# A change to a kernel

A Trainium2 kernel in Tile. Each change is traced through the code before it is run; then its result is given, and at the end why.

## The inputs

From the reference program:

~~~python
D_MODEL = 1024
BATCH = 1
SEQ = 2048
DEPTH = 1
DEC_BATCH = 8
DEC_SEQ = 1
PAST_LEN = 2048
PAGE_SIZE = 128
SSM_WIDTH = D_MODEL
SSM_GROUP = 16
SSM_GROUPS = SSM_WIDTH // SSM_GROUP
SSM_STATE = 64
SSM_CHUNK = 128
N_HEADS = 16
HEAD_DIM = D_MODEL // N_HEADS
N_KV_HEADS = 4
KV_GROUP = N_HEADS // N_KV_HEADS
ATTN_WIDTH = N_HEADS * HEAD_DIM
KV_WIDTH = N_KV_HEADS * HEAD_DIM
WINDOW = 128
ATTN_BLOCK = WINDOW
N_BUCKETS = 32
MAX_DISTANCE = WINDOW
NEG_INF = -1e30
LN_EPS = 1e-5
DEEPNORM_ALPHA = (2 * DEPTH) ** 0.25
DEEPNORM_BETA = (8 * DEPTH) ** -0.25
SPLITS = (SSM_WIDTH, SSM_WIDTH, ATTN_WIDTH, KV_WIDTH, KV_WIDTH, ATTN_WIDTH, D_MODEL, D_MODEL)
D_IN = SSM_WIDTH * 2 + ATTN_WIDTH * 2 + KV_WIDTH * 2 + D_MODEL * 2
kernel_name = "hybrid_s5_swa_gated_decoder_step"
~~~

The reference program's inputs, by name, type and shape:

~~~text
x_prompt: float32 [1, 2048, 1024]
x_sample: float32 [8, 1, 1024]
c_prompt: float32 [1, 1024]
c_sample: float32 [8, 1024]
state_ssm_re: float32 [1, 8, 64, 64]
state_ssm_im: float32 [1, 8, 64, 64]
cache_swa_k: float32 [1, 8, 128, 4, 64]
cache_swa_v: float32 [1, 8, 128, 4, 64]
w_ada: float32 [1, 1024, 3072]
b_ada: float32 [1, 3072]
w_in: float32 [1, 1024, 6656]
ssm_lambda_re: float32 [1, 64, 64]
ssm_lambda_im: float32 [1, 64, 64]
ssm_log_delta: float32 [1, 64]
ssm_b_re: float32 [1, 64, 64, 16]
ssm_b_im: float32 [1, 64, 64, 16]
ssm_c_re: float32 [1, 64, 16, 64]
ssm_c_im: float32 [1, 64, 16, 64]
ssm_d: float32 [1, 1024]
w_glu: float32 [1, 1024, 1024]
b_glu: float32 [1, 1024]
attn_sinks: float32 [1, 16]
rel_bias: float32 [32, 16]
w_branch_s: float32 [1, 1024, 1024]
w_branch_a: float32 [1, 1024, 1024]
w_out: float32 [1, 1024, 1024]
ln_g: float32 [1, 1024]
ln_b: float32 [1, 1024]
~~~

## The kernel

This version passes the check below. Parts that the changes do not touch are left out, as marked.

~~~python
import math
from contextlib import ExitStack
import numpy as np
import concourse.bass as bass
import concourse.tile as tile
from concourse import mybir
F32 = mybir.dt.float32
F32R = mybir.dt.float32r
I32 = mybir.dt.int32
AF = mybir.ActivationFunctionType
OP = mybir.AluOpType
AX = mybir.AxisListType
PSUM = bass.MemoryType.PSUM
DRAM = bass.MemoryType.DRAM
D = 1024
T = 2048
NS = 8
KT = 8
ORD = (0, 3, 1, 4, 2)
G = 64
# ... lines 21 to 31 left out
class Trunk:
    def __init__(self, tc, I, O):
        self.tc, self.nc, self.I, self.O = tc, tc.nc, I, O
    def pool(self, es, name, bufs=1, space=None):
        kw = {"space": space} if space is not None else {}
        return es.enter_context(self.tc.tile_pool(name=name, bufs=bufs, reuse_waits="tile", **kw))
    def split_w(self, parts, st=None):
# ... lines 39 to 43 left out
        hi = self.wp.tile([128, KT, 128], F32R, name="whi")
        lo = self.wp.tile([128, KT, 128], F32R, name="wlo")
        nc.scalar.copy(hi, st)
        nc.vector.tensor_tensor(lo, st, hi, op=OP.subtract)
        return hi, lo
# ... lines 49 to 52 left out
        ps = self.gp.tile([128, 512], F32, name="acc")
# ... lines 54 to 58 left out
    def chunk_k(self, ps, W, X, c, k):
        (hi, lo), (xh, xl), n = W, X[c], CH[c][1]
        for i, (w, x) in enumerate(((hi, xh), (hi, xl), (lo, xh))):
            self.nc.tensor.matmul(ps[:, :n], w[:, k, :], x[:, k, :], start=(k == 0 and i == 0), stop=(k == KT - 1 and i == 2))
    def products(self, jobs, X, nxt=None, tick=None, first=ORD):
        for i, (parts, evac, begin, end) in enumerate(jobs):
# ... lines 65 to 68 left out
            for ci, c in enumerate(ORD if i else first):
# ... lines 70 to 85 left out
    def phase_in(self):
        nc, I = self.nc, self.I
        es = self.es
        self.cp = self.pool(es, "const")
        self.wp = self.pool(es, "wts", 2)
        self.dp = self.pool(es, "scr", 1, DRAM)
        self.ev = self.pool(es, "ev", 2)
        self.xA = self.pool(es, "xA")
        self.tes = ExitStack()
        cp, dp = self.pool(self.tes, "constA"), self.dp
        self.ident = cp.tile([128, 128], F32, name="ident")
        self.cT = cp.tile([128, KT, 9], F32, name="cT")
        self.dT = cp.tile([16, G], F32, name="dT")
        self.qs = cp.tile([128, 8, NS], F32, name="qs")
        self.ks = cp.tile([128, 2, NS], F32, name="ks")
        self.zas = cp.tile([128, 8, NS], F32, name="zas")
# ... lines 102 to 106 left out
        self.vD = dp.tile([T + NS, 256], F32, name="vD")
        self.gateD = dp.tile([9, D], F32, name="gateD")
        self.biasD = dp.tile([16, 128 * 384], F32, name="biasD")
        for nm in ("zs", "gs", "ga", "ys", "pa", "m"):
            setattr(self, nm + "D", [dp.tile([128, T + NS], F32, name=f"{nm}D{i}") for i in range(8)])
        for nm in ("za", "oz"):
            setattr(self, nm + "P", [dp.tile([4, 128, T + NS], F32, name=f"{nm}P{i}") for i in range(2)])
            setattr(self, nm + "D", [getattr(self, nm + "P")[m // 4][m % 4] for m in range(8)])
# ... lines 115 to 120 left out
        with ExitStack() as pes:
            p = self.pool(pes, "p0")
            pp = self.pool(pes, "p0ps", 1, PSUM)
# ... lines 124 to 126 left out
            nc.sync.dma_start(self.ident, I["c_ident"])
# ... lines 128 to 130 left out
            pt = pp.tile([128, KT, 9], F32, name="tr", bufs=4)
            for k in range(KT):
                nc.tensor.transpose(pt[:, k, :], c9[:, k * 128:(k + 1) * 128], self.ident[:9, :9])
            nc.vector.tensor_copy(self.cT, pt)
            c32 = p.tile([128, KT, 32], F32, name="c32")
            nc.gpsimd.memset(c32, 0.0)
            nc.scalar.copy(c32[:, :, :9], pt)
            bn = p.tile([16, 128], F32, name="bn")
            nc.sync.dma_start(bn, I["b_ada"][0, :2 * D].rearrange("(k p) -> k p", p=128))
            pt = pp.tile([128, 16], F32, name="tr", bufs=4)
            nc.tensor.transpose(pt, bn, self.ident[:16, :16])
            bT = p.tile([128, 16], F32, name="bT")
            nc.vector.tensor_copy(bT, pt)
            b1 = p.tile([128, KT], F32, name="b1")
            nc.vector.tensor_scalar(b1, bT[:, KT:], 1.0, None, op0=OP.add)
            pm = pp.tile([128, 4, 128], F32, name="pm")
# ... lines 147 to 155 left out
            def ada(k):
                for q in range(KT):
                    for e in range(2):
                        n = 2 * e + q % 2
                        nc.tensor.matmul(pm[32 * n:32 * n + 32, k % 4], c32[:, q], was[k // 2][:, k % 2, e, q],
                                         start=(q < 2), stop=(q >= KT - 2), tile_position=(0, 32 * n))
                md = p.tile([128, 128], F32, name="md", bufs=2)
                nc.scalar.copy(md, pm[:, k % 4])
                pt = pp.tile([128, 4, 32], F32, name="tr", bufs=4)
                nc.tensor.transpose(pt, md, self.ident)
                for o, b, e in ((sh, bT, 0), (sc, b1, 1)):
                    nc.vector.tensor_copy(o[:, k], pt[:, 2 * e, :9])
                    nc.vector.scalar_tensor_tensor(o[:, k], pt[:, 2 * e + 1, :9], b[:, k:k + 1], o[:, k], op0=OP.add, op1=OP.add)
# ... lines 169 to 173 left out
            for ci, c in enumerate(ORD + (None,)):
                if c is not None:
                    o, n = CH[c]
                    xh = self.xA.tile([128, KT, n], F32R, name=f"hh{c}", tag=f"xh{n}", bufs=3 if n == 512 else 1)
                    xl = self.xA.tile([128, KT, n], F32R, name=f"hl{c}", tag=f"xl{n}", bufs=3 if n == 512 else 1)
# ... lines 179 to 198 left out
                for k in range(KT):
                    if c is not None:
                        while len(pts) <= min(k + (2 if ci == 0 else 0), KT - 1):
                            pt = pp.tile([128, 512], F32, name="tr", bufs=4)
                            for t in range(nt):
                                nc.tensor.transpose(pt[:, t * 128:(t + 1) * 128], xs[t][:, len(pts) * 128:(len(pts) + 1) * 128],
                                                    self.ident)
                            pts.append(pt)
                        pt = pts[k]
# ... lines 208 to 210 left out
                        nc.scalar.activation(xh[:, k, :m], pt[:, :m], AF.Identity, bias=sh[:, k, 0:1], scale=sc[:, k, 0:1])
                        if k in (2, 5):
                            nc.scalar.activation(h[:, :m], pt[:, :m], AF.Identity, bias=sh[:, k, 0:1], scale=sc[:, k, 0:1])
                        else:
                            nc.vector.tensor_scalar(h[:, :m], pt[:, :m], sc[:, k, 0:1], sh[:, k, 0:1], op0=OP.mult, op1=OP.add)
                        (nc.gpsimd if k in (0, 3, 6) else nc.vector).tensor_tensor(xl[:, k, :m], h[:, :m], xh[:, k, :m],
                                                                                  op=OP.subtract)
# ... lines 218 to 223 left out
                if ci == 1:
                    self.early = self.ev.tile([128, 512], F32, name="early", tag="ev")
                    nc.scalar.copy(self.early, acc1)
                if c == 4:
                    x = p.tile([8, D], F32, name="x", bufs=8)
                    nc.sync.dma_start(x, I["x_sample"].rearrange("b s d -> (b s) d"))
                    pt = pp.tile([128, KT, 8], F32, name="tr", bufs=4)
                    for k in range(KT):
                        nc.tensor.transpose(pt[:, k, :], x[:, k * 128:(k + 1) * 128], self.ident[:8, :8])
                    h = p.tile([128, KT, 8], F32, name="hs")
                    nc.vector.tensor_tensor(h, pt, sc[:, :, 1:9], op=OP.mult)
                    nc.vector.tensor_tensor(h, h, sh[:, :, 1:9], op=OP.add)
                    nc.vector.tensor_copy(xh[:, :, 256:264], h)
                    nc.vector.tensor_tensor(xl[:, :, 256:264], h, xh[:, :, 256:264], op=OP.subtract)
# ... lines 238 to 241 left out
    def _cmul(self, eng, o, a, b, t1, t2):
        (orr, oi), (ar, ai), (br, bi) = o, a, b
        tt = eng.tensor_tensor
        tt(t1, ar, br, op=OP.mult)
        tt(t2, ai, bi, op=OP.mult)
        tt(orr, t1, t2, op=OP.subtract)
        tt(t1, ar, bi, op=OP.mult)
        tt(t2, ai, br, op=OP.mult)
        tt(oi, t1, t2, op=OP.add)
    def _exp(self, p, out, x):
# ... lines 252 to 256 left out
        v.tensor_scalar(kf, xc, 1.4426950408889634, MG + 127.0, op0=OP.mult, op1=OP.add)
        ti = p.tile([128, G], I32, name="e_i")
        v.tensor_scalar(ti, kf.bitcast(I32), 23, None, op0=OP.logical_shift_left)
        v.tensor_scalar(kf, kf, MG + 127.0, None, op0=OP.subtract)
        r = p.tile([128, G], F32, name="e_r")
        v.scalar_tensor_tensor(r, kf, -0.693359375, xc, op0=OP.mult, op1=OP.add)
        v.scalar_tensor_tensor(r, kf, 2.12194440e-4, r, op0=OP.mult, op1=OP.add)
        co = [1.0 / math.factorial(i) for i in range(8)]
        v.tensor_scalar(xc, r, co[7], co[6], op0=OP.mult, op1=OP.add)
        for i in range(5, -1, -1):
            v.tensor_tensor(xc, xc, r, op=OP.mult)
            v.tensor_scalar(xc, xc, co[i], None, op0=OP.add)
        v.tensor_tensor(out, xc, ti.bitcast(F32), op=OP.mult)
    def ssm_prep(self):
        nc, tc, I = self.nc, self.tc, self.I
        v = nc.vector
        p, pq, pp = self.prp, self.prp, self.sps
# ... lines 274 to 287 left out
        pl = pp.tile([128, 2, G], F32, name="tr")
        for s in range(2):
            nc.tensor.transpose(pl[:, s, :], nat[:, s].rearrange("g s p -> g (s p)"), self.ident[:64, :64])
        lr, li = small("lr"), small("li")
        v.tensor_copy(lr, pl[:, 0])
        v.tensor_copy(li, pl[:, 1])
        yield
        self._exp(p, dt, dt)
        yield
# ... lines 297 to 299 left out
        yield
# ... lines 301 to 303 left out
        v.tensor_scalar(kf, th, 1.0 / (2 * math.pi), MG, op0=OP.mult, op1=OP.add)
        v.tensor_scalar(kf, kf, MG, None, op0=OP.subtract)
# ... lines 306 to 308 left out
        for cc in (c1, c2, c3):
            v.scalar_tensor_tensor(th, kf, -cc, th, op0=OP.mult, op1=OP.add)
        v.tensor_scalar(th, th, -math.pi, math.pi, op0=OP.max, op1=OP.min)
        sn, hf, cs = small("sn"), small("hf"), small("cs")
        nc.scalar.activation(sn, th, AF.Sin)
        nc.scalar.activation(hf, th, AF.Sin, scale=0.5)
        v.tensor_tensor(cs, hf, hf, op=OP.mult)
        v.tensor_scalar(cs, cs, -2.0, 1.0, op0=OP.mult, op1=OP.add)
        ar, ai = small("ar"), small("ai")
        v.tensor_tensor(ar, mag, cs, op=OP.mult)
        v.tensor_tensor(ai, mag, sn, op=OP.mult)
        yield
        t1, t2 = small("t1"), small("t2")
        nr, den = small("nr"), small("den")
        v.tensor_scalar(nr, ar, -1.0, None, op0=OP.add)
        v.tensor_tensor(den, lr, lr, op=OP.mult)
        v.tensor_tensor(t1, li, li, op=OP.mult)
        v.tensor_tensor(den, den, t1, op=OP.add)
        v.reciprocal(den, den)
        cr, ci = small("cr"), small("ci")
        v.tensor_tensor(t1, nr, lr, op=OP.mult)
        v.tensor_tensor(t2, ai, li, op=OP.mult)
        v.tensor_tensor(t1, t1, t2, op=OP.add)
        v.tensor_tensor(cr, t1, den, op=OP.mult)
        v.tensor_tensor(t1, ai, lr, op=OP.mult)
        v.tensor_tensor(t2, nr, li, op=OP.mult)
        v.tensor_tensor(t1, t1, t2, op=OP.subtract)
        v.tensor_tensor(ci, t1, den, op=OP.mult)
        crs, cis = signed("crs", cr, "dt"), signed("cis", ci, "lr")
        yield
# ... lines 339 to 342 left out
        e = (cs, sn)
        for i in range(3):
            n = (small(f"ec{i}", ("e_x", "hf", "nr")[i]), small(f"es{i}", ("e_r", "th", "den")[i]))
            self._cmul(v, n, e, e, t1, t2)
            e = n
        e8 = e
        for i in range(4):
            tg = (("e_x", "e_r"), ("hf", "th"), ("e_x", "e_r"), ("mag", "li"))[i]
            n = (small(f"fc{i}", tg[0]), small(f"fs{i}", tg[1]))
            self._cmul(v, n, e, e, t1, t2)
            e = n
        e128 = e
        yield
# ... lines 356 to 360 left out
        for k in range(2, 9):
            h = k // 2
            self._cmul(v, (pw[:, 0, k, :], pw[:, 1, k, :]), (pw[:, 0, h, :], pw[:, 1, h, :]),
                       (pw[:, 0, k - h, :], pw[:, 1, k - h, :]), t1, t2)
        yield
        hn = p.tile([64, NS, 2, 64], F32, name="hn", tag="pk", bufs=2)
        nc.sync.dma_start(hn[:, :, 0, :], I["state_ssm_re"][0].rearrange("b g p -> g b p"))
        nc.sync.dma_start(hn[:, :, 1, :], I["state_ssm_im"][0].rearrange("b g p -> g b p"))
        ph = pp.tile([128, NS, G], F32, name="tr")
        for b in range(NS):
            nc.tensor.transpose(ph[:, b, :], hn[:, b].rearrange("g s p -> g (s p)"), self.ident[:64, :64])
        hold = p.tile([128, G, NS], F32, name="hold")
        v.tensor_copy(hold, ph.rearrange("p b g -> p g b"))
        hs = p.tile([128, G, NS], F32, name="hs", tag="bn")
        v.tensor_scalar(hs[0:64], hold[64:128], -1.0, None, op0=OP.mult)
        v.tensor_copy(hs[64:128], hold[0:64])
        ah = p.tile([128, G, NS], F32, name="ah")
        v.tensor_tensor(ah, hold, ar[:, :, None].to_broadcast([128, G, NS]), op=OP.mult)
        v.tensor_tensor(hs, hs, ai[:, :, None].to_broadcast([128, G, NS]), op=OP.mult)
        v.tensor_tensor(ah, ah, hs, op=OP.add)
        yield
        dn = p.tile([64, 16], F32, name="dn")
        nc.sync.dma_start(dn, I["ssm_d"][0].rearrange("(g c) -> g c", c=16))
        pd = pp.tile([16, G], F32, name="tr")
        nc.tensor.transpose(pd, dn, self.ident[:64, :64])
# ... lines 386 to 389 left out
        yield
        def fetch(qd):
            gs = slice(qd * 16, qd * 16 + 16)
# ... lines 393 to 405 left out
        for qd in range(4):
            g0 = qd * 16
            gs = slice(g0, g0 + 16)
# ... lines 409 to 418 left out
            v.tensor_tensor(pk[:, :, oBB:oBB + 16], q1, q2, op=OP.add)
            v.tensor_tensor(q1, bn[:, 1], bc(crs), op=OP.mult)
            v.tensor_tensor(q2, bn[:, 0], bc(ci), op=OP.mult)
            v.tensor_tensor(pk[:, :, oBBs:oBBs + 16], q1, q2, op=OP.subtract)
            yield
            pc = pp.tile([128, 2, 2, 128], F32, name="tr")
            for s in range(2):
                for q in range(2):
                    nc.tensor.transpose(pc[:, s, q, :], cn[:, s, q, :], self.ident)
# ... lines 428 to 439 left out
            yield
            for oC, oS, e, first in ((oC1, oS1, e8, 1), (oC2, oS2, e128, 0)):
                if first:
# ... lines 443 to 449 left out
                lv = 1 if first else 2
                while lv < 16:
                    if first:
# ... lines 453 to 466 left out
                v.tensor_tensor(q1, q1, q2, op=OP.add)
                v.tensor_scalar(q1, q1, -0.5, 1.5, op0=OP.mult, op1=OP.add)
# ... lines 469 to 471 left out
                if not first:
                    v.tensor_scalar(pk[:, :, oN2:oN2 + 16], S, -1.0, None, op0=OP.mult)
                yield
            nc.sync.dma_start(self.packD[qd], pk)
            yield
    def u_job(self, up, m):
# ... lines 478 to 483 left out
        def evac(c, ps):
# ... lines 485 to 487 left out
            nc.scalar.copy(u[:, :, 8 + o // 8:8 + (o + n) // 8], ps[:, :n].rearrange("p (n j) -> p j n", j=8))
            if c == 4:
                nc.scalar.copy(u[:, 0, 0:8], ps[:, 256:264])
                nc.scalar.copy(u[:, 7, 264:272], ps[:, 256:264])
# ... lines 492 to 505 left out
    def kq_job(self, m):
        nc = self.nc
        def evac(c, ps):
            o, n = CH[c]
            z = self.ev.tile([128, 512], F32, name="kq", tag="ev")
            nc.scalar.copy(z[:, :n], ps[:, :n])
# ... lines 512 to 515 left out
            if c == 4 and m < 2:
                pt = self.sps.tile([128, 2, 128], F32, name="tr", bufs=1)
                nc.tensor.transpose(pt[:, 0], z[:, 128:256], self.ident)
                nc.tensor.transpose(pt[:8, 1], z[:, 256:264], self.ident)
                kn = self.ev.tile([128, 2, 128], F32, name="kn", tag="ev")
                nc.vector.tensor_copy(kn[:, 0], pt[:, 0])
                nc.vector.tensor_copy(kn[:8, 1], pt[:8, 1])
                ms = slice(m * 128, (m + 1) * 128)
                nc.sync.dma_start(self.O["pk"][0, 0].rearrange("w g d -> w (g d)")[:, ms], kn[:, 0])
                nc.sync.dma_start(self.O["sk"][0, :, 127].rearrange("b g d -> b (g d)")[:, ms], kn[:8, 1])
        w = self.I["w_in"][0]
        return (self.cols(w, K0 + m * 128) if m < 2 else self.cols(w, Q0 + (m - 2) * 128)), evac, None, None
    def raw_job(self, i):
        nc = self.nc
        c0, m, dst = self.rawq[i]
        def evac(c, ps):
            o, n = CH[c]
            z = self.ev.tile([128, 512], F32, name="zr", tag="ev")
            nc.scalar.copy(z[:, :n], ps[:, :n])
            nc.scalar.dma_start(dst[:, o:o + n], z[:, :n])
        return self.raw_parts(i), evac, None, None
    def raw_parts(self, i):
        c0, m, _ = self.rawq[i]
        return self.cols(self.I["w_in"][0], c0 + m * 128)
    def gate(self, p):
# ... lines 541 to 548 left out
        for k in range(KT):
            w = p.tile([128, D], F32, name="wg")
            nc.sync.dma_start(w, wa[k * 128:(k + 1) * 128, 2 * D:])
            for n in range(4):
                nc.tensor.matmul(pg[32 * n:32 * n + 9], self.cT[:, k, :], w[:, n * 256:(n + 1) * 256],
                                 start=(k == 0), stop=(k == KT - 1), tile_position=(0, 32 * n))
            yield
        for n in range(4):
            r = slice(32 * n, 32 * n + 9)
            nc.vector.tensor_tensor(gr[r], gr[r], pg[r], op=OP.add)
            nc.sync.dma_start(self.gateD[:, n * 256:(n + 1) * 256], gr[r])
        yield
    def phase1(self, ues, up):
        nc, I = self.nc, self.I
        w = I["w_in"][0]
        with ExitStack() as ses:
            self.sps = self.pool(ses, "sp1", 2, PSUM)
            with ues, ExitStack() as es:
                self.prp = self.pool(es, "prep")
# ... lines 568 to 576 left out
                self.products(jobs, self.X, self.cols(w, ZA0), self.every(3, side), first=ORD[1:])
                for _ in side:
                    pass
            with ExitStack() as es:
                p = self.pool(es, "p1z", 2)
                side = self.gate(p)
                self.products([self.za_job(m) for m in range(2)], self.X, self.cols(w, ZA0 + 256), self.every(2, side))
                for _ in side:
                    pass
                self.v_proj(p)
        for nm, src in (("sk", "cache_swa_k"), ("sv", "cache_swa_v")):
            self.tc.keep_in_program_order(
                nc.sync.dma_start(self.O[nm][0, :, 0:127].rearrange("b w g d -> b w (g d)"),
                                  I[src][0, :, 1:128].rearrange("b w g d -> b w (g d)")))
    def v_proj(self, p):
# ... lines 592 to 596 left out
        nc.scalar.copy(vh, st)
        nc.vector.tensor_tensor(vl, st, vh, op=OP.subtract)
        for c, (o, n) in enumerate(CH):
            xh, xl = self.X[c]
            for t in range((n + 127) // 128):
# ... lines 602 to 604 left out
                ts = slice(t * 128, t * 128 + mt)
                for k in range(KT):
                    for x, w in ((xh, vh), (xh, vl), (xl, vh)):
                        nc.tensor.matmul(ps[:mt, :256], x[:, k, ts], w[:, k, :], start=(i == 0), stop=(i == 23))
                        i += 1
                vt = self.ev.tile([128, 256], F32, name="vt", tag="ev")
                nc.scalar.copy(vt[:mt], ps[:mt, :256])
                if mt == 128:
                    nc.scalar.dma_start(self.vD[o + t * 128:o + t * 128 + 128], vt)
                else:
                    nc.scalar.dma_start(self.vD[T:T + NS], vt[:8])
                    nc.sync.dma_start(self.O["sv"][0, :, 127].rearrange("b g d -> b (g d)"), vt[:8])
        nc.sync.dma_start(self.O["pv"][0, 0].rearrange("w g d -> w (g d)"), self.vD[T - 128:T])
    @staticmethod
    def pipeline(units, stages, ii):
        n = len(units)
        for t in range(ii * (n - 1) + len(stages)):
            for u in range(n):
                s = t - ii * u
                if 0 <= s < len(stages):
                    stages[s](units[u])
            yield
    def ssm_pairs(self, p, pp, ii):
# ... lines 628 to 636 left out
        def load(s):
            pr = s["pr"]
            m, gl = divmod(2 * pr, 8)
            qd, gi = divmod(2 * pr, 16)
# ... lines 641 to 646 left out
        def b_mat(s):
# ... lines 648 to 654 left out
            v.tensor_tensor(bt, bt, b2, op=OP.add)
            rot_tables(s, 0)
        def rot_tables(s, g):
            pk = s["pk"]
            if g == 0:
                s["rot"] = p.tile([128, 2, 2, 256], F32, name="rot")
                s["cs"], s["sn"] = s["rot"][:, 0], s["rot"][:, 1]
# ... lines 662 to 665 left out
            def lo(o):
                return pk[:, g, None, None, o:o + 16].to_broadcast(B)
            ov = s["rot"][:, :, g].rearrange("p e (a b) -> p e a b", a=16)
            v.tensor_tensor(ov, up(oC2), lo(oC1), op=OP.mult)
            v.tensor_tensor(tm.rearrange("p e (a b) -> p e a b", a=16), up(oN2), lo(oS1), op=OP.mult)
            v.tensor_tensor(s["rot"][:, :, g], s["rot"][:, :, g], tm, op=OP.add)
        def c_mat(s):
            pk = s["pk"]
            ps = pp.tile([128, 2, 128], F32, name="tr", bufs=1)
            for g in range(2):
                nc.tensor.transpose(ps[:, g], s["bt"][:, g].rearrange("p c j -> p (c j)"), self.ident)
            s["bl"] = p.tile([128, 2, 128], F32, name="bl", bufs=1)
            nc.scalar.copy(s["bl"], ps)
# ... lines 679 to 684 left out
            v.tensor_tensor(ce, ce, c2, op=OP.add)
            rot_tables(s, 1)
        def t_mat(s):
            pr, pk, ce = s["pr"], s["pk"], s["ce"]
            ps = pp.tile([64, 128], F32, name="tr", bufs=1)
            dg = p.tile([64, 16], F32, name="dg", bufs=1)
            kt = p.tile([64, 128], F32, name="kt", tag="tm", bufs=1)
            for g in range(2):
                nc.tensor.matmul(ps[32 * g:32 * g + 32], pk[:, g, oBB:oBB + 32], ce[:, g, 0:8].rearrange("p k c -> p (k c)"),
                                 start=True, stop=True, tile_position=(0, 32 * g))
            for g in range(2):
                gq.tensor_tensor(dg[32 * g:32 * g + 16], self.ident[:16, :16],
                                 self.dT[:, 2 * pr + g:2 * pr + g + 1].to_broadcast([16, 16]), op=OP.mult)
            nc.scalar.copy(kt, ps)
            for g in range(2):
                r = slice(32 * g, 32 * g + 16)
                v.tensor_tensor(kt[r, 0:16], dg[r], ps[r, 0:16], op=OP.add)
            td = tD[pr % 2]
# ... lines 703 to 707 left out
        def x_in(s):
            pk, cs, sn = s["pk"], s["cs"], s["sn"]
            xp = pp.tile([128, 2, 512], F32, name="xp", bufs=1)
            for g in range(2):
                nc.tensor.matmul(xp[:, g, :264], s["bl"][:, g], s["u"][:, g, 8:272], start=True, stop=True)
            t1 = s["t1"] = p.tile([128, 2, 256], F32, name="t1", bufs=1)
# ... lines 714 to 716 left out
            v.tensor_tensor(t1, X, cs, op=OP.mult)
            v.tensor_tensor(t2[0:64], X[64:128], sn[64:128], op=OP.mult)
            v.tensor_tensor(t2[64:128], X[0:64], sn[0:64], op=OP.mult)
            pr = s["pr"]
            v.tensor_tensor(self.hnew[:, 2 * pr:2 * pr + 2], pk[:, :, oAH:oAH + 8], xp[:, :, 256:264], op=OP.add)
            v.tensor_tensor(t1, t1, t2, op=OP.add)
        def scan(s):
            pk, cs, sn, t1 = s["pk"], s["cs"], s["sn"], s["t1"]
            for g in range(2):
                v.tensor_tensor_scan(t1[:, g], pk[:, g, oR8:oR8 + 1].to_broadcast([128, 256]), t1[:, g], 0.0,
                                     op0=OP.mult, op1=OP.add)
# ... lines 728 to 731 left out
            v.tensor_tensor(t2[0:64], t1[64:128], sn[64:128], op=OP.mult)
            v.tensor_tensor(t2[64:128], t1[0:64], sn[0:64], op=OP.mult)
            v.tensor_tensor(t1, t1, cs, op=OP.mult)
            v.tensor_tensor(t2, t1, t2, op=OP.subtract)
            pr = s["pr"]
            gq.tensor_copy(self.sfin[:, 2 * pr:2 * pr + 2], S[:, :, 264])
        def y_out(s):
            m, gl = s["m"], s["gl"]
            yp = pp.tile([128, 2, 512], F32, name="yp", bufs=1)
# ... lines 741 to 747 left out
                nc.scalar.dma_start(self.yD[m][(gl + g) * 16:(gl + g + 1) * 16].rearrange("c j n -> j c n"), y[:, g])
        def gap(s):
            pass
        stages = [load, gap, b_mat, c_mat, t_mat, x_in, gap, scan, gap, gap, gap, y_out]
        return self.pipeline([{"pr": i} for i in range(32)], stages, ii)
    def states_out(self, p, pp):
        nc, O = self.nc, self.O
        pt = pp.tile([64, 128], F32, name="tr", bufs=1)
        nc.tensor.transpose(pt, self.sfin, self.ident)
        st = p.tile([64, 128], F32, name="sfo", bufs=1)
        nc.vector.tensor_copy(st, pt)
        nc.sync.dma_start(O["pr"][0, 0], st[:, 0:64])
        nc.sync.dma_start(O["pi"][0, 0], st[:, 64:128])
        for h in range(2):
            pt = pp.tile([64, 4, 128], F32, name="tr", bufs=1)
            for b in range(4):
                nc.tensor.transpose(pt[:, b], self.hnew[:, :, h * 4 + b], self.ident)
            st = p.tile([64, 4, 128], F32, name="hno", bufs=1)
            nc.vector.tensor_copy(st, pt)
            nc.sync.dma_start(O["sr"][0, h * 4:h * 4 + 4].rearrange("b g p -> g b p"), st[:, :, 0:64])
            nc.sync.dma_start(O["si"][0, h * 4:h * 4 + 4].rearrange("b g p -> g b p"), st[:, :, 64:128])
    def phase2(self, n2, ii):
        self.rawq = [(ZS0, m, self.zsD[m]) for m in range(8)] + [(GS0, m, self.gsD[m]) for m in range(8)] + \
                    [(GA0, m, self.gaD[m]) for m in range(8)]
        with ExitStack() as es:
            pp = self.sps = self.pool(es, "sp2", 2, PSUM)
            p = self.pool(es, "p2", 2)
            self.hnew = p.tile([128, G, NS], F32, name="hnew", bufs=1)
            self.sfin = p.tile([128, G], F32, name="sfin", bufs=1)
            side = self.ssm_pairs(p, pp, ii)
            jobs = [self.za_job(m) for m in range(2, 8)] + [self.kq_job(m) for m in range(10)] + [self.raw_job(i) for i in range(n2)]
            self.products(jobs, self.X, self.raw_parts(n2), lambda: next(side, None))
            for _ in side:
                pass
            self.states_out(p, pp)
    def softmax(self, p, t1, mx, sk, nh, kw):
        nc = self.nc
        v = nc.vector
        v.tensor_reduce(mx, t1[:, :, kw], axis=AX.X, op=OP.max)
        v.tensor_tensor(mx, mx, sk, op=OP.max)
        nm = p.tile([128, nh], F32, name="nm")
        v.tensor_scalar(nm, mx, -1.0, None, op0=OP.mult)
        es = p.tile([128, nh], F32, name="es")
        v.tensor_tensor(es, sk, mx, op=OP.subtract)
        den = p.tile([128, nh], F32, name="den")
        for h in range(nh):
            nc.scalar.activation(t1[:, h, kw], t1[:, h, kw], AF.Exp, bias=nm[:, h:h + 1], accum_out=den[:, h:h + 1])
        nc.scalar.activation(es, es, AF.Exp)
        v.tensor_tensor(den, den, es, op=OP.add)
        v.reciprocal(den, den)
        for h in range(nh):
            v.tensor_scalar(t1[:, h, kw], t1[:, h, kw], den[:, h:h + 1], None, op0=OP.mult)
    def attn_setup(self, p, pp):
        nc, I = self.nc, self.I
        oh = p.tile([32, 129], F32, name="oh")
        nc.sync.dma_start(oh, I["c_onehot"])
        rb = p.tile([32, 16], F32, name="rb")
        nc.sync.dma_start(rb, I["rel_bias"])
        pr = pp.tile([16, 129], F32, name="pt", bufs=2)
# ... lines 807 to 813 stand in the diff
        pb = pp.tile([128, 129], F32, name="pt", bufs=2)
        nc.tensor.matmul(pb, rr.rearrange("b s h -> b (s h)"), oh, start=True, stop=True)
        t1 = p.tile([128, 1, 129], F32, name="t1s")
        nc.vector.tensor_copy(t1[:, 0], pb)
        yield
        kc = p.tile([128, NS, 256], F32, name="kc")
        vc = p.tile([128, NS, 256], F32, name="vc")
        nc.sync.dma_start(kc, I["cache_swa_k"][0].rearrange("b w g d -> w b (g d)"))
        nc.sync.dma_start(vc, I["cache_swa_v"][0].rearrange("b w g d -> w b (g d)"))
        vn = p.tile([1, NS, 256], F32, name="vn")
        nc.sync.dma_start(vn, self.vD[T:T + NS].rearrange("(o b) d -> o b d", o=1))
        sk = p.tile([128, 1], F32, name="sk")
        nc.sync.dma_start(sk, bass.AP(tensor=I["attn_sinks"].tensor, offset=I["attn_sinks"].offset,
                                      ap=[[0, NS], [1, 16], [1, 1]]))
        qm = p.tile([128, 2048], F32, name="qm")
        nc.gpsimd.memset(qm, 0.0)
        for m in range(8):
            P, g = m // 4, m % 4 // 2
            for s in range(2):
                o = P * 128 + 2 * m + s
                nc.gpsimd.tensor_copy(qm[g * 64:(g + 1) * 64, o:o + 7 * 272 + 1:272], self.qs[s * 64:(s + 1) * 64, m, :])
        yield
        ss = pp.tile([128, 129], F32, name="po", bufs=1)
        for b in range(NS):
            pk = pp.tile([128, 2, 128], F32, name="pt", bufs=2)
            for P in range(2):
                nc.tensor.transpose(pk[:, P], kc[:, b, P * 128:(P + 1) * 128], self.ident)
            kt = p.tile([128, 2, 129], F32, name="kts", bufs=2)
            nc.vector.tensor_copy(kt[:, :, 0:128], pk)
            nc.vector.tensor_copy(kt[:, :, 128], self.ks[:, :, b])
# ... lines 844 to 854 stand in the diff
        pT = p.tile([128, NS, 32], F32, name="pTs")
        pl = p.tile([1, NS, 32], F32, name="pls")
        nc.gpsimd.memset(pT, 0.0)
        nc.gpsimd.memset(pl, 0.0)
# ... lines 859 to 869 stand in the diff
        po = pp.tile([128, 2, 2, 128], F32, name="po", bufs=1)
        for i in range(2):
            for P in range(2):
                nc.tensor.transpose(po[:, i, P], so[:, i, P * 128:(P + 1) * 128], self.ident)
        yield
        oz = p.tile([128, 8, NS], F32, name="ozs")
        pv = po.rearrange("p i q (n h) -> p q h i n", n=4)
        for s in range(2):
            for P in range(2):
                for g in range(2):
                    hd = 8 * P + 4 * g + s
                    m = 4 * P + 2 * g
                    nc.scalar.copy(oz[s * 64:(s + 1) * 64, m:m + 2].rearrange("p a (i n) -> p a i n", i=2),
                                   pv[g * 64:(g + 1) * 64, P, hd:hd + 3:2])
        nc.vector.tensor_tensor(oz, oz, self.zas, op=OP.mult)
        for P in range(2):
            nc.scalar.dma_start(self.ozP[P][:, :, T:].rearrange("a p n -> p a n"), oz[:, 4 * P:4 * P + 4])
        yield
    def attn_blocks(self, p, pp, ii):
        nc, I = self.nc, self.I
        v = nc.vector
# ... lines 891 to 900 stand in the diff
        def load(s):
            P, blk = s["P"], s["blk"]
            ts = slice(128 * blk, 128 * blk + 128)
            if blk == 0:
                bias = cur["bias"] = p.tile([128, 8, 384], F32, name="bias", bufs=1)
                for i in range(4):
                    for e in range(2):
                        src = self.biasD[8 * P + 2 * i + e, 127:127 + 383 * 128].rearrange("(i l) -> i l", l=383)
                        nc.sync.dma_start(bias[:, 4 * e + i, 0:256], src[:, 0:256])
                        nc.sync.dma_start(bias[:, 4 * e + i, 256:384], src[:, 0:128])
            s["bias"] = cur["bias"]
            s["kw"] = slice(0, 256) if blk else slice(0, 128)
            s["hs"] = (0, 1) if blk else (0,)
            s["qf"] = p.tile([128, 4, 128], F32, name="qf", bufs=1)
            nc.sync.dma_start(s["qf"], self.qD[P][:, :, ts].rearrange("a p n -> p a n"))
# ... lines 916 to 926 stand in the diff
            q1 = p.tile([128, 4, 128], F32R, name="q1", bufs=1)
            nc.scalar.copy(q0[A], qf[A])
            v.tensor_tensor(q0[B], qf[A], q0[A], op=OP.subtract)
            nc.scalar.copy(q1[B], qf[B])
            v.tensor_tensor(q1[A], qf[B], q1[B], op=OP.subtract)
            s["q"] = (q0, q1)
# ... lines 933 to 987 stand in the diff
            pp = self.pool(es, "sp3", 2, PSUM)
            with ExitStack() as es2:
                p = self.pool(es2, "p3s")
                side = self.attn_setup(p, pp)
                self.products([self.raw_job(i) for i in range(n2, n2 + n3)], self.X, self.raw_parts(n2 + n3),
                              lambda: next(side, None))
                for _ in side:
                    pass
            with ExitStack() as es2:
                p = self.pool(es2, "p3", 2)
                side = self.attn_blocks(p, pp, ii)
                self.products([self.raw_job(i) for i in range(n2 + n3, 22)], self.X, self.raw_parts(22), lambda: next(side, None))
                for _ in side:
                    pass
    def turn(self, jobs, X, nxt, src, where):
        new = [None] * 5
        def load(c):
            new[c] = self.load_x(c, src, where[c])
        load(0)
        self.products(jobs[:1], X, jobs[1][0])
        parts, evac, begin, end = jobs[1]
        def last(c, ps):
            evac(c, ps)
            if c != 2:
                load({0: 1, 1: 2, 3: 3, 4: 4}[c])
        self.products([(parts, last, begin, end)], X, nxt)
        return new
    def load_x(self, c, src, where):
        nc = self.nc
        n = CH[c][1]
        pool = self.xA if where == "A" else self.xB
        b = 3 if where == "A" and n == 512 else 1
        hi = pool.tile([128, KT, n], F32R, name=f"xh{c}", tag=f"xh{n}", bufs=b)
        lo = pool.tile([128, KT, n], F32R, name=f"xl{c}", tag=f"xl{n}", bufs=b)
        parts = self.y_parts(n) if src == self.from_y else [(lambda a: a[:, :, :n],) * 2]
        for k in range(KT):
            if k % 2 == 0:
                if self.nxst == 1 and k % 4:
                    st = self.wp.tile([128, 2, 512], F32, name="xst", tag="wst", bufs=1)
                else:
                    st = self.st.tile([128, 2, 512], F32, name="xst", bufs=self.nxst)
            src(k, c, st[:, k % 2])
            if k % 2:
                for sv, xv in parts:
                    nc.scalar.copy(xv(hi[:, k - 1:k + 1]), sv(st))
                    nc.vector.tensor_tensor(xv(lo[:, k - 1:k + 1]), sv(st), xv(hi[:, k - 1:k + 1]), op=OP.subtract)
        return hi, lo
    def from_y(self, k, c, st):
        nc = self.nc
        o, n = CH[c]
        n -= n % 256
        nc.sync.dma_start(st[:, :n].rearrange("p (j n) -> p j n", j=8), self.yD[k][:, :, 8 + o // 8:8 + (o + n) // 8])
        if c == 4:
            nc.sync.dma_start(st[:, 256:264], self.yD[k][:, 0, 0:8])
    @staticmethod
    def y_parts(n):
        m = n - n % 256
        out = [(lambda a: a[:, :, :m].rearrange("p k (j n) -> p k n j", j=8),
# ... lines 1046 to 1059 left out
    def phase4(self):
        nc, I = self.nc, self.I
        v, gq = nc.vector, nc.gpsimd
        es = ExitStack()
        self.tes.close()
        self.xB = self.pool(self.es, "xB")
        self.st = self.pool(es, "st4", 2)
# ... lines 1067 to 1071 left out
        def glu(m):
            def evac(c, ps):
# ... lines 1074 to 1077 left out
                nc.scalar.activation(sg[:, :n], ps[:, :n], AF.Sigmoid, bias=bg[:, m:m + 1])
                nc.scalar.activation(zs[:, :n], z[:, :n], AF.Sigmoid)
                gq.tensor_tensor(zs[:, :n], zs[:, :n], z[:, :n], op=OP.mult)
                gq.tensor_tensor(z[:, :n], X[c][0][:, m], X[c][1][:, m], op=OP.add)
# ... lines 1082 to 1086 left out
        self.products(jobs[:6], X, jobs[6][0], first=(0, 3, 1, 2, 4))
# ... lines 1088 to 1100 left out
        def branch_s(m):
            def evac(c, ps):
# ... lines 1103 to 1108 left out
                gq.tensor_tensor(t[:, :n], t[:, :n], pa[:, :n], op=OP.add)
# ... lines 1110 to 1117 left out
        es.close()
        self.ges.close()
        self.phase5(Wo, X0)
    def w_out_half(self, h):
        nc = self.nc
        wo = self.I["w_out"][0]
        hi = self.xA.tile([128, KT, 512], F32R, name=f"woh{h}", tag="xh512", bufs=3)
        lo = self.xA.tile([128, KT, 512], F32R, name=f"wol{h}", tag="xl512", bufs=3)
        for q in range(4):
# ... lines 1127 to 1132 left out
            qs = slice(q * 128, (q + 1) * 128)
            nc.scalar.copy(hi[:, :, qs], st)
            nc.vector.tensor_tensor(lo[:, :, qs], st, hi[:, :, qs], op=OP.subtract)
        return hi, lo
    def phase5(self, Wo, X0):
        nc, I = self.nc, self.I
        v, gq = nc.vector, nc.gpsimd
        es = ExitStack()
        gp = self.pool(es, "gp5", 4, PSUM)
        p = self.st = self.pool(es, "st5", 2)
# ... lines 1143 to 1160 left out
        for ci, c in enumerate(seq):
# ... lines 1162 to 1166 left out
            for t in range((n + 127) // 128):
# ... lines 1168 to 1180 left out
                if r0:
                    xs = self.ev.tile([128, KT, 64], F32R, name="xs", tag="ev")
                    for q in range(2):
                        nc.scalar.copy(xs[:, :, 32 * q:32 * q + 32], X[q][:, :, n - mt:n])
                for h in range(D // w):
                    i = 0
                    hs = slice(h * w, (h + 1) * w)
                    if r0:
                        ps = gp.tile([128, 512], F32, name="po")
# ... lines 1190 to 1195 left out
                        tb = self.ev.tile([32, 512], F32, name="tb", tag="ev")
                        nc.scalar.copy(tb, ps[32:64])
                        v.tensor_tensor(r[:32, hs], tb, ps[:32], op=OP.add)
                        v.tensor_tensor(r[:32, hs], r[:32, hs], gt[:32, hs], op=OP.mult)
                    else:
                        ps = gp.tile([128, 512], F32, name="po")
                        ts = slice(t * 128, t * 128 + mt)
                        ws = slice(h * w % 512, h * w % 512 + w)
                        for k in range(KT):
                            for a, b in ((0, 0), (0, 1), (1, 0)):
                                nc.tensor.matmul(ps[:, :w], X[a][:, k, ts], Wo[h * w // 512][b][:, k, ws], start=(i == 0), stop=(i == 23))
                                i += 1
                        v.tensor_tensor(r[:, hs], ps[:, :w], gt[:, hs], op=OP.mult)
                    v.scalar_tensor_tensor(r[:mt, hs], x[:mt, hs], ALPHA, r[:mt, hs], op0=OP.mult, op1=OP.add)
                    v.bn_stats(bs[:mt, h], r[:mt, hs])
# ... lines 1211 to 1213 left out
                v.tensor_scalar(rs[:mt], mv[:mt, 1:2], 1e-5, None, op0=OP.add)
                gq.tensor_tensor(rs[:mt], rs[:mt], mh[:mt], op=OP.pow)
                if last:
                    parts = [(slice(0, 384), v, v), (slice(768, D), gq, gq), (slice(384, 768), v, v)]
                else:
                    parts = [(slice(0, D), v, v if mt < 128 else gq)]
                for c_, e1, e2 in parts:
                    v.tensor_scalar(r[:mt, c_], r[:mt, c_], mv[:mt, 0:1], rs[:mt], op0=OP.subtract, op1=OP.mult)
                    e1.tensor_tensor(r[:mt, c_], r[:mt, c_], lg[:mt, c_], op=OP.mult)
                    e2.tensor_tensor(r[:mt, c_], r[:mt, c_], lb[:mt, c_], op=OP.add)
                    nc.sync.dma_start(ydst[:, c_], r[r0:mt, c_])
        es.close()
    def run(self):
        self.es = ExitStack()
        with self.es:
# ... lines 1229 to 1238 left out
_OUTS = [("y", (1, 2048, 1024)), ("ys", (8, 1, 1024)), ("pr", (1, 1, 64, 64)), ("pi", (1, 1, 64, 64)),
         ("pk", (1, 1, 128, 4, 64)), ("pv", (1, 1, 128, 4, 64)), ("sr", (1, 8, 64, 64)), ("si", (1, 8, 64, 64)),
         ("sk", (1, 8, 128, 4, 64)), ("sv", (1, 8, 128, 4, 64))]
# ... lines 1242 to 1245 left out
def kernel(**inputs):
# ... lines 1247 to 1262 left out
    return tuple(r.results[0][f"out_{n}"] for n, _ in _OUTS)
~~~

## The check

Each version is built for the chip and then run in the instruction-level simulator with its race detector on. The run must end, and the outputs must be finite and agree with the reference within bounds. A version can fail by a data race, a semaphore race, a deadlock, NaN or inf, wrong values, a read of memory that it has not written, or a refusal by the build. The simulator fills memory that was never written with NaN and refuses most reads of bytes that still belong to an earlier tile. Tile gives a tile its slot at its first write; tiles of one tag take their slots in the order in which the code first writes them, while other ready work may be reordered; a deadlock over slots is found when the kernel is built.

## Change 1, to the kernel above

~~~diff
--- before.py
+++ after.py
@@ -807,7 +807,7 @@
         nc.tensor.matmul(pr, rb, oh, start=True, stop=True)
         fr = p.tile([16, 384], F32, name="fr")
         nc.vector.memset(fr, NEG)
-        nc.vector.tensor_copy(fr[:, 127:256], pr)
+        nc.vector.tensor_scalar(fr[:, 127:256], pr, 8.0, None, op0=OP.mult)
         nc.sync.dma_start(self.biasD.rearrange("h (r l) -> h r l", l=384), fr[:, None, :].to_broadcast([16, 128, 384]))
         rr = p.tile([32, NS, 16], F32, name="rr")
         nc.vector.tensor_copy(rr, rb[:, None, :].to_broadcast([32, NS, 16]))
@@ -844,11 +844,13 @@
             for P in range(2):
                 i = b * 2 + P
                 nc.tensor.matmul(ss, qm[:, i * 128:(i + 1) * 128], kt[:, P], start=(i == 0), stop=(i == 15))
-            yield
+            if b % 2:
+                yield
         nc.vector.scalar_tensor_tensor(t1[:, 0], ss, 0.125, t1[:, 0], op0=OP.mult, op1=OP.add)
         mx = p.tile([128, 1], F32, name="mxs")
         self.softmax(p, t1, mx, sk, 1, slice(0, 129))
-        yield
+        for _ in range(4):
+            yield
         pk = pp.tile([128, 2, 128], F32, name="pt", bufs=2)
         nc.tensor.transpose(pk[:, 0], t1[:, 0, 0:128], self.ident)
         nc.tensor.transpose(pk[0:1, 1], t1[:, 0, 128:129], self.ident)
@@ -859,11 +861,13 @@
         nc.vector.tensor_copy(pT[:, :, 0:16], pk[:, 0].rearrange("p (b h) -> p b h", b=NS))
         nc.vector.tensor_copy(pl[:, :, 0:16], pk[0:1, 1].rearrange("p (b h) -> p b h", b=NS))
         po = pp.tile([128, 2, 256], F32, name="po", bufs=1)
-        for b in range(NS):
-            i, n = divmod(b, 4)
-            r = slice(32 * n, 32 * n + 32)
-            nc.tensor.matmul(po[r, i], pT[:, b], vc[:, b], start=True, stop=False, tile_position=(0, 32 * n))
-            nc.tensor.matmul(po[r, i], pl[:, b], vn[:, b], start=False, stop=True, tile_position=(0, 32 * n))
+        yield
+        for i in range(2):
+            for pm, vm, first in ((pT, vc, True), (pl, vn, False)):
+                for n in range(4):
+                    b = 4 * i + n
+                    nc.tensor.matmul(po[32 * n:32 * n + 32, i], pm[:, b], vm[:, b], start=first, stop=not first,
+                                     tile_position=(0, 32 * n))
         so = p.tile([128, 2, 256], F32, name="so")
         nc.vector.tensor_copy(so, po)
         yield
@@ -891,10 +895,10 @@
         A, B = slice(0, 64), slice(64, 128)
         sn = p.tile([128, 16], F32, name="skn", bufs=1)
         nc.sync.dma_start(sn, bass.AP(tensor=I["attn_sinks"].tensor, offset=I["attn_sinks"].offset, ap=[[0, 128], [1, 16]]))
-        sk = p.tile([128, 16], F32, name="skb", bufs=1)
+        nsk = p.tile([128, 16], F32, name="skb", bufs=1)
         for P in range(2):
-            v.tensor_copy(sk[:, 8 * P:8 * P + 8].rearrange("p (s i) -> p s i", s=2),
-                          sn[:, 8 * P:8 * P + 8].rearrange("p (i s) -> p s i", s=2))
+            v.tensor_scalar(nsk[:, 8 * P:8 * P + 8].rearrange("p (s i) -> p s i", s=2),
+                            sn[:, 8 * P:8 * P + 8].rearrange("p (i s) -> p s i", s=2), -1.0, None, op0=OP.mult)
         kh = p.tile([128, 2, 256], F32R, name="kh", bufs=1)
         kl = p.tile([128, 2, 256], F32R, name="kl", bufs=1)
         cur = {}
@@ -916,11 +920,8 @@
             s["kf"] = p.tile([128, 2, 128], F32, name="kf", bufs=1)
             for h in range(2):
                 nc.sync.dma_start(s["kf"][h * 64:(h + 1) * 64], self.kD[P][:, ts].rearrange("(g d) n -> d g n", g=2))
-            vf = p.tile([128, 128], F32, name="vf", bufs=3)
-            nc.sync.dma_start(vf, self.vD[ts, P * 128:(P + 1) * 128])
-            old = cur.get("v")
-            s["v"] = (vf, old) if blk % 2 == 0 else (old, vf)
-            cur["v"] = vf
+            s["vf"] = p.tile([128, 2, 64], F32, name="vf", bufs=1)
+            nc.sync.dma_start(s["vf"], self.vD[ts, P * 128:(P + 1) * 128].rearrange("t (g d) -> t g d", g=2))
         def conv(s):
             qf, kf = s["qf"], s["kf"]
             q0 = p.tile([128, 4, 128], F32R, name="q0", bufs=1)
@@ -933,55 +934,81 @@
             h = slice(128 * (s["blk"] % 2), 128 * (s["blk"] % 2) + 128)
             nc.scalar.copy(kh[:, :, h], kf)
             v.tensor_tensor(kl[:, :, h], kf, kh[:, :, h], op=OP.subtract)
+            vs = p.tile([128, 2, 128], F32R, name="vs", bufs=3)
+            nc.scalar.copy(vs[:, :, 0:64], s["vf"])
+            v.tensor_tensor(vs[:, :, 64:128], s["vf"], vs[:, :, 0:64], op=OP.subtract)
+            old = cur.get("v")
+            s["v"] = (vs, old) if s["blk"] % 2 == 0 else (old, vs)
+            cur["v"] = vs
         def scores(s, e):
             kw, qs = s["kw"], s["q"][e]
             b0 = 0 if s["blk"] % 2 else 128
-            t1 = s["t", e] = p.tile([128, 4, 256], F32, name="t1", bufs=3)
+            t1 = s["t", e] = p.tile([128, 4, 256], F32, name="t1", bufs=4)
+            if e == 0:
+                s["nm"] = p.tile([128, 8], F32, name="nm")
             for g in range(2):
                 ps = pp.tile([128, 2, 256], F32, name="ps", bufs=2)
                 for a2 in range(2):
                     for i, kk in enumerate((kh, kl)):
                         nc.tensor.matmul(ps[:, a2, kw], qs[:, 2 * g + a2], kk[:, g, kw], start=(i == 0), stop=(i == 1))
-                hd = slice(4 * e + 2 * g, 4 * e + 2 * g + 2)
-                v.scalar_tensor_tensor(t1[:, 2 * g:2 * g + 2, kw], ps[:, :, kw], 0.125, s["bias"][:, hd, b0:b0 + kw.stop],
-                                       op0=OP.mult, op1=OP.add)
-        def soft(s, e):
-            mx = p.tile([128, 4], F32, name="mx")
-            g4 = 4 * (2 * s["P"] + e)
-            self.softmax(p, s["t", e], mx, sk[:, g4:g4 + 4], 4, s["kw"])
+                for a2 in range(2):
+                    h = 4 * e + 2 * g + a2
+                    hs = 8 * s["P"] + h
+                    v.tensor_tensor_reduce(t1[:, 2 * g + a2, kw], ps[:, a2, kw], s["bias"][:, h, b0:b0 + kw.stop], -0.125,
+                                           nsk[:, hs:hs + 1], OP.add, OP.min, s["nm"][:, h:h + 1])
+        def soft(s):
+            kw, nm = s["kw"], s["nm"]
+            es = p.tile([128, 8], F32, name="es")
+            v.tensor_tensor(es, nm, nsk[:, 8 * s["P"]:8 * s["P"] + 8], op=OP.subtract)
+            den = p.tile([128, 8], F32, name="den")
+            nc.scalar.activation(es, es, AF.Exp)
+            for h in range(8):
+                t1 = s["t", h // 4][:, h % 4, kw]
+                nc.scalar.activation(t1, t1, AF.Exp, bias=nm[:, h:h + 1], scale=-1.0, accum_out=den[:, h:h + 1])
+            v.tensor_tensor(den, den, es, op=OP.add)
+            v.reciprocal(den, den)
+            for h in range(8):
+                t1 = s["t", h // 4][:, h % 4, kw]
+                v.tensor_scalar(t1, t1, den[:, h:h + 1], None, op0=OP.mult)
         def trans(s, e):
             for h in s["hs"]:
-                pt = pp.tile([128, 4, 128], F32, name="pt", bufs=2)
+                pt = pp.tile([128, 2, 2, 128], F32, name="pt", bufs=2)
                 for a in range(4):
-                    nc.tensor.transpose(pt[:, a], s["t", e][:, a, h * 128:(h + 1) * 128], self.ident)
-                s["pT", e, h] = p.tile([128, 4, 128], F32, name="pT", bufs=4)
-                nc.scalar.copy(s["pT", e, h], pt)
-        def pv(s):
-            s["po"] = pp.tile([128, 4, 128], F32, name="po", bufs=1)
-            s["z4"] = p.tile([128, 4, 128], F32, name="z4")
-            nc.sync.dma_start(s["z4"], self.zaP[s["P"]][:, :, s["blk"] * 128:(s["blk"] + 1) * 128].rearrange("a p n -> p a n"))
+                    nc.tensor.transpose(pt[:, a // 2, a % 2], s["t", e][:, a, h * 128:(h + 1) * 128], self.ident)
+                if e == 0:
+                    s["pT", h] = [p.tile([128, 2, 2, 2, 128], F32R, name=f"p{w}{h}", bufs=1) for w in "hl"]
+                hi, lo = (x[:, :, e] for x in s["pT", h])
+                nc.scalar.copy(hi, pt)
+                v.tensor_tensor(lo, pt, hi, op=OP.subtract)
+        def pv(s, g):
+            if g == 0:
+                s["z4"] = p.tile([128, 4, 128], F32, name="z4")
+                nc.sync.dma_start(s["z4"], self.zaP[s["P"]][:, :, s["blk"] * 128:(s["blk"] + 1) * 128].rearrange("a p n -> p a n"))
+                s["o4"] = p.tile([128, 4, 128], F32, name="o4")
+            po = pp.tile([128, 2, 2, 128], F32, name="po", bufs=1)
             hs = s["hs"]
-            for g in range(2):
-                a = slice(2 * g, 2 * g + 2)
-                for h in hs:
-                    for e in range(2):
-                        nc.tensor.matmul(s["po"][e * 64:(e + 1) * 64, a], s["v"][h][:, g * 64:(g + 1) * 64], s["pT", e, h][:, a],
-                                         start=(h == hs[0]), stop=(h == hs[-1]))
+            pr = po.rearrange("p e a q -> p (e a q)")
+            for h in hs:
+                hi, lo = (x[:, g].rearrange("p e a q -> p (e a q)") for x in s["pT", h])
+                nc.tensor.matmul(pr, s["v"][h][:, g], hi, start=(h == hs[0]), stop=False)
+                nc.tensor.matmul(pr[0:64], s["v"][h][:, g, 0:64], lo, start=False, stop=(h == hs[-1]))
+            tb = p.tile([64, 2, 2, 128], F32, name="tb", bufs=1)
+            nc.scalar.copy(tb, po[64:128])
+            for e in range(2):
+                v.tensor_tensor(s["o4"][64 * e:64 * e + 64, 2 * g:2 * g + 2], tb[:, e], po[0:64, e], op=OP.add)
         def out(s):
             P, blk = s["P"], s["blk"]
             ts = slice(blk * 128, (blk + 1) * 128)
-            o4 = p.tile([128, 4, 128], F32, name="o4")
-            nc.scalar.copy(o4, s["po"])
+            o4 = s["o4"]
             nc.gpsimd.tensor_tensor(o4, o4, s["z4"], op=OP.mult)
             nc.sync.dma_start(self.ozP[P][:, :, ts].rearrange("a p n -> p a n"), o4)
-        def s3(s):
-            scores(s, 1)
-            soft(s, 0)
-        def s7(s):
-            pv(s)
+        def s9(s):
+            pv(s, 1)
             out(s)
-        stages = [load, conv, lambda s: scores(s, 0), s3, lambda s: soft(s, 1), lambda s: trans(s, 0),
-                  lambda s: trans(s, 1), s7]
+        def gap(s):
+            pass
+        stages = [load, conv, lambda s: scores(s, 0), lambda s: scores(s, 1), soft, gap, lambda s: trans(s, 0),
+                  lambda s: trans(s, 1), lambda s: pv(s, 0), gap, s9]
         return self.pipeline([{"P": P, "blk": b} for P in range(2) for b in range(16)], stages, ii)
     def phase3(self, n2, n3, ii):
         with ExitStack() as es:
~~~

### Trace

1. Hunks in order.
 - `fr[:, 127:256]` becomes 8·bias (this feeds `biasD`).
 - The yields in `attn_setup` move.
 - The `po` matmuls there are reordered to all `pT` then all `pl`, for each `i`.
 - `sk` becomes the negated `nsk`.
 - `vf` drops to one buffer, shape [128,2,64]. A split `vs` (F32R, 3 buffers) is made in `conv`.
 - `t1` goes to 4 buffers. Scores become a fused `tensor_tensor_reduce` into `nm`.
 - `soft` covers 8 heads.
 - `pT` becomes four F32R tiles `ph0`, `pl0`, `ph1`, `pl1`, one buffer each.
 - `pv` runs per `g`, with a new `tb`. `o4` moves into `pv`, and there are eleven stages.

2. Is the factor 8 undone everywhere? `fr` is printed going only to `biasD`. The decode path takes `t1` from `pb`, which comes from `rb` and `oh`, and keeps 0.125 on `ss`. In `scores`, (ps + 8·bias)·(−0.125) = −(0.125·ps + bias). A masked entry is NEG·(−0.125). Taking NEG as the reference's −1e30, that is 1.25e29: finite, and large under a min.

3. Softmax signs. `nm` = min(−sink, min(−score)) = −max. The Exp computes exp(−t1 + nm) = exp(score − max). `es` = nm − nsk = sink − max. The denominator adds both. Index `hs` = 8P + 4e + 2g + a2 equals the old 4·(2P+e) plus 2g+a2. This depends on `tensor_tensor_reduce` taking (scale, scalar, op0, op1, accumulator) in that order with the scalar as the seed. The Trainium skill does not say. Its operands are one PSUM tensor, one SBUF tensor and an SBUF pointer scalar, within the one-PSUM-input limit for VectorE.

4. Who writes `nm` before `soft` reads it? Stage 2 writes columns 0–3 and stage 3 writes 4–7. Stage 4 reads all eight. `t1` outside `kw` is never read: block 0 has `kw` 0:128 and `hs` = (0,). So unwritten columns 128:256 stay untouched there.

5. Decode `po`. For i=0, n=0..3 each start in their own quadrant, and the four `pl` matmuls then add. Only then does i=1 start, clearing bits of finished groups in the same bank. The Trainium skill's PSUM page makes the zero region bank × quadrant, so the interleaved n groups are independent. All eight outputs [32,256] get written before `so` copies them.

6. `pv` by hand, block 1, g=0: `hs` = (0,1).
 - h=0: `vs[:, 0]` is [128,128], hi columns then lo. With `hi` it writes 128 rows × 512 columns, start set. `vs[..., 0:64]` with `lo` then adds to rows 0–63.
 - h=1: both add with start False, bits already set.
 - Rows 0–63 hold vh·ph + vh·pl, and rows 64–127 hold vl·ph. `tb` copies the latter and the add joins them; only vl·pl is dropped.
 Rows 64–127 never see `stop=True`. The PSUM page says the last flag has no observable effect.

7. Layout of the probabilities. `pt[:, a//2, a%2]` is [g, a2]. `x[:, :, e]` of [128,2,2,2,128] has shape [128, g, a2, q], which matches. `x[:, g]` flattens to (e a q), 512 wide, matching `pr`. `o4[64e.., 2g:2g+2]` from `tb[:, e]` and `po[0:64, e]` restores the old pair order. That add reads one SBUF and one PSUM input, and the `lo` subtract likewise.

8. Key and value halves. An even block gives (`vs`, old) and an odd one (old, `vs`), matching the `kh` half `blk % 2`. Block 0 of P=0 has old None but uses h=0 only. Block 0 of P=1 also uses h=0 only.

9. Could slots deadlock? `ii` is left out.
 - `ph0` is written at stage 6 and last read at stage 10, so in code order the next unit follows if ii ≥ 4.
 - `vs` of unit u is last read at ii(u+1)+10, while unit u+3 writes at ii(u+3)+1. With ii=4 the write comes one tick earlier in code.
 The waiting copy of u+3 is not needed by u+1's `pv`, which uses `ph`, `pl` and `vs` of units up to u+1 and the single `po`, whose first writes stay in unit order for ii ≥ 2. Other ready work can be scheduled past it, so no cycle appears. `conv` and `scores` already need ii ≥ 2, since `kh` halves are reused.

10. PSUM. `pt` 2, `po` 1 and `ps` 2 buffers are each one bank (2·2·128·4 = 2048 bytes). The bank count is unchanged.

11. SBUF growth per partition: `t1` +4096; `vf` 1536 to 512, −1024; `vs` +3072; `pT` −8192; the four new tiles +16384; `tb` +2048; statistics about +64. Net is about 16.4 KB, so the total matters.
 - `p3`: bias 12288, `kh`+`kl` 4096, `qf` 2048, `kf` 1024, `vf` 512, `q0`+`q1` 4096, `vs` 3072, `t1` 16384, new tiles 16384, `z4` 4096, `o4` 4096, `tb` 2048, small 320. Sum 70464.
 - `xA`: three 512 pairs 98304; the 264 pair 16896; a 256 pair 16384 if the remaining chunk is 256. Sum 131584.
 - `wts` about 20480, `ev` 4096, printed `constA` 1632.
 The estimate is 228256, before `const` and unseen tiles.

12. Is that too much? 224 KiB is 229376, leaving about 1.1 KB. With the 16 KiB descriptor scratch reserved, the limit is about 208 KiB and this would be refused. The scratch serves SWDGE, and every printed DMA is issued from sync or scalar, so it may be configured away in left-out `kernel` lines. The older version totals about 211.8 KB and fits either limit, so it decides nothing. The sum cannot be closed.

13. Races: each new cross-engine access goes through tiles of pools. `po` read by ScalarE then VectorE shares a bank, which Tile serialises.

14. Arithmetic, indices and lifetimes hold. The riskiest new access is the `po[64:128]` copy beside `po[0:64]`, closed by `start=(h == hs[0])` covering all 128 rows and by Tile's bank ordering. The main residual danger is space at build (H), then the unseen operand order in step 3. A pass is forecast with moderate confidence.

Verdict before the run: it passes the check (chance of passing: 66 in 100).

### Result

The version was refused by the build.

~~~text
ValueError: Not enough space for pool "p3" with 68.8125 kb per partition, max_allocated=0 in MemoryType.SB. There was 53.71875 kb per partition left
  Pool allocated at kernel.py:37
  line 1288, in kernel: Trunk(tc, I, O).run()
  line 1255, in run: with self.es:
~~~

## Trying a fix

Steps 11 and 12 found this fault. Step 11's 70464 bytes for `p3` is exactly the message's 68.8125 kb; 53.71875 kb was left, so 15456 bytes must go. The four one-buffer probability tiles and `bufs=4` on `t1` bring most of the growth.

~~~diff
--- before.py
+++ after.py
@@ -944,5 +944,5 @@
             kw, qs = s["kw"], s["q"][e]
             b0 = 0 if s["blk"] % 2 else 128
-            t1 = s["t", e] = p.tile([128, 4, 256], F32, name="t1", bufs=4)
+            t1 = s["t", e] = p.tile([128, 4, 256], F32, name="t1", bufs=2)
             if e == 0:
                 s["nm"] = p.tile([128, 8], F32, name="nm")
@@ -983,7 +983,5 @@
         def pv(s, g):
             if g == 0:
-                s["z4"] = p.tile([128, 4, 128], F32, name="z4")
-                nc.sync.dma_start(s["z4"], self.zaP[s["P"]][:, :, s["blk"] * 128:(s["blk"] + 1) * 128].rearrange("a p n -> p a n"))
-                s["o4"] = p.tile([128, 4, 128], F32, name="o4")
+                s["o4"] = p.tile([128, 4, 128], F32, name="o4", bufs=1)
             po = pp.tile([128, 2, 2, 128], F32, name="po", bufs=1)
             hs = s["hs"]
@@ -993,5 +991,5 @@
                 nc.tensor.matmul(pr, s["v"][h][:, g], hi, start=(h == hs[0]), stop=False)
                 nc.tensor.matmul(pr[0:64], s["v"][h][:, g, 0:64], lo, start=False, stop=(h == hs[-1]))
-            tb = p.tile([64, 2, 2, 128], F32, name="tb", bufs=1)
+            tb = self.ev.tile([64, 2, 2, 128], F32, name="tb", tag="ev")
             nc.scalar.copy(tb, po[64:128])
             for e in range(2):
@@ -1001,5 +999,7 @@
             ts = slice(blk * 128, (blk + 1) * 128)
             o4 = s["o4"]
-            nc.gpsimd.tensor_tensor(o4, o4, s["z4"], op=OP.mult)
+            z4 = self.ev.tile([128, 4, 128], F32, name="z4", tag="ev")
+            nc.sync.dma_start(z4, self.zaP[P][:, :, ts].rearrange("a p n -> p a n"))
+            nc.gpsimd.tensor_tensor(o4, o4, z4, op=OP.mult)
             nc.sync.dma_start(self.ozP[P][:, :, ts].rearrange("a p n -> p a n"), o4)
         def s9(s):
~~~

Two `t1` buffers save 8192 bytes, `z4` and `tb` in `ev` 4096 and 2048, one `o4` buffer 2048. `p3` becomes 54080 bytes, 52.8125 kb, under 53.71875. At a likely `ii` of 4, `trans` of a unit precedes the next unit's `scores`; smaller values only wait. `tb` is done before `z4` takes an `ev` slot. The build stopped before values were tested, so the operand order of `tensor_tensor_reduce` remains the main hidden risk. Chance of passing: 77 in 100.

The patched version stopped with an error in the simulator.

~~~text
RuntimeError: Attempt to read from psum tensor po_9502 but that data is in the middle of an accumulation group. 
~~~

### A second try, on top of the first

The run shows that the space fault of the first try is gone and that it hid another one. The message names a PSUM tensor `po_9502` read inside an open accumulation group. In `pv`, the `hi` matmul writes all 128 rows of `pr` with `stop=False`. Only the `lo` matmul carries `stop=(h == hs[-1])`, and it writes `pr[0:64]`. Rows 64 to 127 therefore never close, and `nc.scalar.copy(tb, po[64:128])` reads them. The change's narrow `lo` matmul set this off. In `attn_setup`, each `po` region is closed by its `pl` matmul over the same rows, so it is not the culprit. The repair must close every row that `hi` opened, also where `hs` is (0,). Swapping the order cannot do that with one `h`, so `lo` takes the whole `vs` and writes all rows.

~~~diff
--- before.py
+++ after.py
@@ -990,5 +990,5 @@
                 hi, lo = (x[:, g].rearrange("p e a q -> p (e a q)") for x in s["pT", h])
                 nc.tensor.matmul(pr, s["v"][h][:, g], hi, start=(h == hs[0]), stop=False)
-                nc.tensor.matmul(pr[0:64], s["v"][h][:, g, 0:64], lo, start=False, stop=(h == hs[-1]))
+                nc.tensor.matmul(pr, s["v"][h][:, g], lo, start=False, stop=(h == hs[-1]))
             tb = self.ev.tile([64, 2, 2, 128], F32, name="tb", tag="ev")
             nc.scalar.copy(tb, po[64:128])
~~~

Both matmuls now cover the same 128 rows and 512 columns, so the last one closes the group before `tb` is copied. Rows 64 to 127 gain the low value times low probability product, which belongs to the exact sum, so the result stays right. No tile or byte is added. What remains is the operand order and sign of `tensor_tensor_reduce`, whose values no run has yet compared, and later tile lifetimes. Chance of passing: 85 in 100.

The patched version passed the check.

The run confirms that the space fault and the open group are gone, and its values bear out the operand order and sign in `tensor_tensor_reduce`; the patched version was not run on a chip. The first try cures the space fault; the second meets a rule of the check alone. Given up are the second `o4` buffer, the early `z4` load and two `t1` buffers; the wider `lo` matmul adds the low-by-low product. No hunk was tested alone. The first try's "likely `ii` of 4" rests on left-out lines, and the run does not show whether "smaller values only wait" was put to the test. Its sentence that steps 11 and 12 found the fault says too much: they counted the bytes but left the limit open, and the forecast was a pass. Its sentence that `tb` is done before `z4` takes an `ev` slot is not assured either: `ev` has two buffers, so the load of `z4` can fill one while `tb` still holds the other, which is harmless.

## Why change 1 failed

The pools open together must fit the partition, and the build counts this before anything runs. The passing kernel's pool needed 54016 bytes by its printed shapes, before any padding of its 16-byte statistics tiles, and fitted with at most 992 to spare. By the same count the change adds 16448.

The space left fits a limit of about 208 KiB: the other pools would then hold about 158,000 bytes, against the trace's 157792. That the 16 KiB descriptor scratch is reserved, as on the Trainium skill's SBUF page, is therefore likely.

The second fault has its own rule, which the simulator applies: rows still in the middle of an accumulation group may not be read, and a matmul with `stop=True` that covers them closes them. The Trainium skill's PSUM page says that the last flag has no observable effect on hardware and that a synchronised read of a partial sum is allowed, so here only the check objects. Before the change, the last matmul on each half of the rows carried the flag.

On a chip. The build refuses this version, so no program exists and nothing reaches a chip.

The trace in hindsight. Step 12 went wrong. Step 11 had added the printed tiles to 228256 bytes. Step 12 then said that the scratch "may be configured away", since every printed DMA is issued from sync or scalar, and left the sum open. That is no evidence of a larger limit. Against about 208 KiB the estimate is over by more than 15,000 bytes; the true shortfall was 15456.

Even at 224 KiB only 1120 bytes remained before `const` and unseen tiles, so 66 in 100 did not follow. The same step said that the older version "decides nothing". At about 211808 bytes it leaves only about 1,200 under 208 KiB, which should have given the 16448 added bytes more weight in the forecast.

Step 6 saw that rows 64 to 127 never get `stop=True` and excused it with what hardware does. The check is stricter, and the first try kept that line as well. The run after it stopped there. Step 14 then called the `po[64:128]` copy "closed by `start=(h == hs[0])`"; that flag opens a group and closes nothing.

The patched version passed with the operand order of step 3 unchanged. The slot reasoning of step 9 was not tested as written, because the patches changed the buffer counts of `t1` and `o4` and moved `z4` and `tb` to `ev`.

To carry over. When a change enlarges or multiplies tiles in an SBUF pool, add all live pools in bytes and compare with the roughly 208 KiB that the Trainium skill gives as usable on trn2; take 224 KiB only if a printed line frees the scratch. When matmuls of one group cover different rows, see that a `stop=True` covers every row that is read, since the check refuses to read rows still in the middle of a group even where the hardware does not.
